# A change to a kernel

A Trainium2 kernel in raw Bass. Each change is traced through the code before it is run; then its result is given, and at the end why.

## The inputs

From the reference program:

~~~python
D_MODEL = 1024
BATCH = 1
SEQ = 4096
DEPTH = 1
DEC_BATCH = 1
DEC_SEQ = 32
PAST_LEN = 4096
CHUNK = 64
D_MIX = D_MODEL
D_A = D_MIX // 2
D_B = D_MIX - D_A
CONV_A = 3
CONV_B = 31
RMS_EPS = 1e-6
LN_EPS = 1e-5
D_IN = 4 * D_A + 3 * D_B
SPLITS = [D_A, 2 * D_A, 3 * D_A, 4 * D_A, 4 * D_A + D_B, 4 * D_A + 2 * D_B]
kernel_name = "hybrid_shortconv_conformerconv_stream_step"
_drawn_inputs = setup_inputs
def setup_inputs(seed: int = 0) -> dict:
    key = jax.random.key(seed)
    ks = jax.random.split(key, 14)
    f32 = jnp.float32
    return {
        "x_prompt": jax.random.normal(ks[0], (BATCH, SEQ, D_MODEL), f32),
        "x_sample": jax.random.normal(ks[1], (DEC_BATCH, DEC_SEQ, D_MODEL), f32),
        "state_conv_a": jax.random.normal(ks[2], (DEPTH, DEC_BATCH, CONV_A - 1, D_A), f32),
        "state_conv_b": 0.5 * jax.random.normal(ks[3], (DEPTH, DEC_BATCH, CONV_B - 1, D_B), f32),
        "norm_g": 1.0 + 0.02 * jax.random.normal(ks[4], (DEPTH, D_MODEL), f32),
        "w_in": jax.random.normal(ks[5], (DEPTH, D_MODEL, D_IN), f32) * D_MODEL ** -0.5,
        "conv_a_w": jax.random.normal(ks[6], (DEPTH, CONV_A, D_A), f32) * CONV_A ** -0.5,
        "conv_b_w": jax.random.normal(ks[7], (DEPTH, CONV_B, D_B), f32) * CONV_B ** -0.5,
        "conv_b_bias": 0.02 * jax.random.normal(ks[8], (DEPTH, D_B), f32),
        "ln_b_g": 1.0 + 0.02 * jax.random.normal(ks[9], (DEPTH, D_B), f32),
        "ln_b_b": 0.02 * jax.random.normal(ks[10], (DEPTH, D_B), f32),
        "w_out": jax.random.normal(ks[11], (DEPTH, D_MIX, D_MODEL), f32) * D_MIX ** -0.5,
        "final_norm_g": 1.0 + 0.02 * jax.random.normal(ks[12], (D_MODEL,), f32),
    }
def setup_inputs(seed=0):
    import zlib
    import numpy as np
    out = dict(_drawn_inputs(seed))
    spreads = {}
    factors = {'conv_b_bias': 6.37, 'ln_b_g': 8.0, 'ln_b_b': 8.0, 'final_norm_g': 2.888}
    for name, (base, spread) in spreads.items():
        noise = np.random.default_rng([zlib.crc32(name.encode()), seed]).standard_normal(out[name].shape)
        drawn = base * np.exp(spread * noise) if base else spread * noise
        out[name] = __import__('jax').numpy.asarray(drawn.astype(out[name].dtype))
    for name, factor in factors.items():
        out[name] = (out[name] * factor).astype(out[name].dtype)
    return out
~~~

## The kernel

This version passes the check below. Parts that the changes do not touch are left out, as marked.

~~~python
import concourse.bass as bass
from concourse import mybir
from contextlib import ExitStack
F32 = mybir.dt.float32
F32R = mybir.dt.float32r
I32 = mybir.dt.int32
ALU = mybir.AluOpType
ACT = mybir.ActivationFunctionType
P = 128
D = 1024
KC = D // P
DA = 512
JT = DA // P
# ... lines 14 to 16 left out
RMS_EPS, LN_EPS = 1e-6, 1e-5
RMS_SCALE = D ** -0.5
# ... lines 19 to 24 left out
STAT_ROWS = TB // STAT_COLS
HALF = KC // 2
# ... lines 27 to 34 left out
II, III = G14, 4 * G14
PRODUCTS = 7 * (III - II)
# ... lines 37 to 44 left out
FIRST_TILES = [(n, t) for b in range(2) for n in range(2) for t in (2 * b, 2 * b + 1)]
TILE_AT = {nt: c + 1 for c, nt in enumerate(FIRST_TILES + [(n, t) for n in range(2, G14) for t in range(4)])}
# ... lines 47 to 111 left out
    before, after, end = {}, {}, {}
    for n in range(PERIODS):
        quota = tap_quota(n)
        before[n], after[n] = [], []
        for part, limit in ((before[n], min(4, quota)), (after[n], quota)):
# ... lines 117 to 128 left out
OB = 512
RT = OB // P
OBLOCKS = SEQ // OB
LN_OPS = 18
SAMPLE_ROWS = SEQ // P
RSQRT_SEED = 1597463007.0
ACC_BANK, STAT_BANK = 6, 7
FIRST_BANK = [7, 6]
HI_ORDER = [0, 1, 3, 2, 4, 5, 6]
def build_program(nc, A):
    ctx = ExitStack()
    with ctx:
        def sb(name, shape, dt=F32, scope=ctx):
            return scope.enter_context(nc.sbuf_tensor(name, shape, dt))
# ... lines 143 to 146 left out
        def sem(name):
            return ctx.enter_context(nc.semaphore(name))
# ... lines 149 to 153 left out
        ident = sb("ident", [P, P])
# ... lines 155 to 157 left out
        bias_b = sb("conv_b_bias_sb", [P, JT])
        wa = sb("conv_a_taps", [P, JT, KA])
        hist_b = sb("hist_b", [P, JT, HB])
        hist_a = sb("hist_a", [P, JT, HA])
        v_carry = sb("v_carry", [P, JT, HB])
        u_carry = sb("u_carry", [P, JT, HA])
        ln_g = sb("ln_g", [P, JT])
        ln_b = sb("ln_b", [P, JT])
# ... lines 166 to 171 stand in the diff
        ssq = sb("row_mean_sq", [P, 2])
        mean_sq = sb("row_mean_sq_eps", [P, 2])
        rstd = sb("rstd", [P, 2])
        early = ExitStack()
        v = sb("v", [P, 2, VW], F32, early)
        acc = sb("conv_b_out", [P, 944], F32, early)
        sets = sb("sets", [P, 2, 4, TB], F32, early)
        ca = sb("conv_a_acc", [P, 2 * TB], F32, early)
# ... lines 180 to 193 left out
        tb_split, tb = sb_two("ln_tmp_b", [P, 2, OB])
# ... lines 195 to 199 left out
        cb = [cb0, cb1]
        MIX = [mix1, mix2]
        MIX_F32 = [mix1_f32, mix2_f32]
        ps = ctx.enter_context(nc.psum_tensor("ps", [P, 8, 512], F32))
# ... lines 204 to 223 left out
        def wait_chunks_free(eng, g):
            if g >= 2:
                eng.wait_ge(tile_done, TILE_AT[g - 2, 3])
# ... lines 227 to 236 left out
        def out_pair(s):
            return ps[:, 2 * s:2 * s + 2, :].rearrange("p b t -> p (b t)")
        def slot_of(q):
            return (q + 4) % 9
# ... lines 241 to 247 stand in the diff
            slot = late_slot(r)
            return 16 * (len([q for q in range(PRODUCTS) if slot_of(q) == slot])
                         + len([x for x in range(r + 1) if late_slot(x) == slot]))
        def late_after(p):
            return next((r for r in range(p + 1, 4 * G14) if late_slot(r) == late_slot(p)), None)
        def late_split(n, part):
            g = n - III
# ... lines 255 to 261 left out
        ready0 = sem("pool_consts_ready")
# ... lines 263 to 269 left out
        x01_lo = sem("x01_lo")
# ... lines 271 to 288 left out
        w_lo_w = sem("w_lo_of_weights")
# ... lines 290 to 294 left out
        tile_done = sem("tile_done")
        product_done = sem("product_done")
        half_done = sem("half_tile_done")
# ... lines 298 to 325 left out
        ln_var_hi = sem("ln_square_sum_hi")
        ln = sem("ln_steps")
# ... lines 328 to 333 stand in the diff
        b_hi = sem("mixed_b_hi")
        out_done = sem("rows_multiplied")
# ... lines 336 to 345 left out
        def wait_tile(eng, n, t):
            if unit(n) == 0:
                eng.wait_ge(tile_done, TILE_AT[n, t])
            elif unit(n) == 4:
                eng.wait_ge(half_done, 4 * (n - III) + 2 * t + 2)
            else:
                eng.wait_ge(product_done, product(n, P4))
        def wait_evacuated(eng, n, t):
            if kind(n) == "zz" or t in (0, 2):
                eng.wait_ge(act_made, ACT_AT[n, TILE_QUARTER[t]])
            else:
                eng.wait_ge(dve_made, DVE_AT[n, F2[kind(n)] + ("1" if t == 1 else "2")])
# ... lines 358 to 379 left out
        def wait_d_free(eng, n):
            m = n - 2
            if m >= II:
                eng.wait_ge(c22_made, min(m, III - 1) - II + 1)
# ... lines 384 to 409 left out
        def x_slot_free(eng, w, i):
            if w == 1:
                if i < 3:
                    eng.wait_ge(tile_done, 4 * (II - 1))
# ... lines 414 to 416 left out
                    eng.wait_ge(w_lo_w, 2 * G14)
                else:
                    eng.wait_ge(tile_done, 4 * (II - 1) + (2 if i < 5 else 4))
# ... lines 420 to 433 left out
        def row_tiles(L):
            if is_last(L):
                return [(SAMPLE_ROWS, 0, SAMPLE)]
            return [(RT * L + r, r % 2, P) for r in range(RT)]
        def more(L, ahead):
# ... lines 439 to 446 stand in the diff
            else:
                eng.wait_ge(cb_in[s], 8 * (L - s))
        def wait_mix(eng, first, arrived, L, s):
            if isinstance(L, int) and L == 0:
# ... lines 451 to 455 left out
        def _(sp):
# ... lines 457 to 464 left out
            def load_row(w, r):
                if w == 1 and r == 0:
                    sp.wait_ge(w_sum, 8)
                    sp.wait_ge(w_lo_w, 4)
# ... lines 469 to 471 left out
            def load_st(w, x):
                if w == 1:
                    sp.wait_ge(x01_lo, 8)
# ... lines 475 to 483 left out
            def spread_rstd(w, b):
# ... lines 485 to 487 left out
                sp.dma_start(spread[:, 0:TB], rstd_d[:, at:at + TB].to_broadcast([P, TB])).then_inc(x_spread, 16)
# ... lines 489 to 503 left out
            def load_w(g):
                if g >= 2:
                    done = 1 if g == 2 else g
                    sp.wait_ge(w_sum, 4 * done)
                    sp.wait_ge(w_lo_w, 2 * done)
                for f in range(2):
                    src = A["w_in"][weight_tiles(g)[f]].rearrange("p (c m) -> p c m", c=2)
                    sp.dma_start(raw_weights(g, f), src).then_inc(w_in[f][g % 2], 16)
            def store_forms(g):
                dst = forms_d[g].rearrange("p (c l m) -> p c l m", c=8, l=2)
                sp.wait_ge(w_lo_w, 2 * g + 2)
# ... lines 515 to 521 left out
            def load_form(q):
# ... lines 523 to 527 left out
                if 5 <= q < 9:
                    sp.wait_ge(tile_done, 4 * II)
# ... lines 530 to 532 left out
            def load_late(r):
                if r < 9:
                    sp.wait_ge(product_done, PRODUCTS + r - 8)
                else:
                    sp.wait_ge(half_done, late_before(r) + 1)
# ... lines 538 to 581 left out
            def load_wo(e):
                if e == 0:
                    sp.wait_ge(product_done, PRODUCTS)
# ... lines 585 to 589 left out
            def first_loads(g, half):
# ... lines 591 to 604 left out
                if g == 10 and half == 0:
                    sp.wait_ge(half_done, 40)
                if g in (10, 11):
                    load_first(cb1, conv_d, 1, j, first_cb[1])
            def load_cb(L, s):
                sp.wait_ge(ln, ln_event(L - 2, LN_OPS))
                w = ln_width(L)
                src = conv_d.rearrange("(j p) t -> p j t", p=P)[:, :, bass.ds(ln_cols(L), w)]
                sp.dma_start(cb[s][:, :, 0:w], src).then_inc(cb_in[s], 16)
            def load_mix(L, s):
                if not isinstance(L, int) or L >= 2:
                    sp.wait_ge(out_done, RT * (L - 1))
# ... lines 617 to 619 left out
                    sp.dma_start(MIX_F32[s][:, 0, at:at + JT, 0:w], src).then_inc(arrived[s], 16)
            for x in range(2):
# ... lines 622 to 635 stand in the diff
                prepare_x(n, True)
                store_convs(n)
                spill(n - 1)
                prepare_x(n, False)
                if n + 2 < II:
                    load_w(n + 2)
# ... lines 642 to 697 left out
            sp.wait_ge(half_done, 4 * G14)
# ... lines 699 to 702 left out
            sp.dma_start(fgain[:, :], A["final_norm_g"].to_broadcast([P, D])).then_inc(fg_in, 16)
# ... lines 704 to 714 left out
            sp.wait_ge(y_out[1], 16 * (SEQ // P // 2))
        @block.gpsimd
# ... lines 717 to 726 stand in the diff
                pool.wait_ge(h_sumsq, count)
                pool.tensor_tensor(mean_sq[0:rows, r:r + 1], ssq[0:rows, r:r + 1], eps[0:rows, :],
                                   ALU.add).then_inc(h_ms, 1)
                pool.wait_ge(h_ms, count)
                pool.tensor_tensor(rstd[0:rows, r:r + 1], mean_sq[0:rows, r:r + 1],
                                   minus_half[0:rows, :], ALU.pow).then_inc(h_rstd, 1)
            def x_row_rstd(b, count):
                cols = slice(STAT_COLS * b, STAT_COLS * (b + 1))
                pool.wait_ge(x_ms, count)
                need(pool, rstd_out, 16 * (count - 4))
                pool.tensor_tensor(x_rs[0:STAT_ROWS, cols], x_var[0:STAT_ROWS, cols],
                                   minus_half[0:STAT_ROWS, :].to_broadcast([STAT_ROWS, STAT_COLS]),
                                   ALU.pow).then_inc(x_rstd, 1)
            def x_mean_square(w, b):
                cols = slice(STAT_COLS * b, STAT_COLS * (b + 1))
                pool.wait_ge(row_sq, 8 * (w - 1) + STAT_COLS * (b + 1))
                pool.tensor_tensor(x_var[0:STAT_ROWS, cols], x_sq_sum[0:STAT_ROWS, cols],
                                   eps[0:STAT_ROWS, :].to_broadcast([STAT_ROWS, STAT_COLS]), ALU.add).then_inc(x_ms, 1)
            def x_scale(w, e):
                pool.wait_ge(x_gain, 16 * (w - 1) + e + 1)
                pool.wait_ge(x_spread, 16 * stat_count(w, e // KC))
                part = st[:, e // HALF, e % HALF, :]
                pool.tensor_tensor(part, part, spread[:, 0:TB], ALU.mult).then_inc(x_scaled, 1)
# ... lines 750 to 809 left out
            def second_block(n):
# ... lines 811 to 815 left out
                if kind(n) == "ga":
                    pool.wait_ge(act_made, ACT_AT[n, "B"])
                    pool.tensor_tensor(v[:, q % 2, HB + TB:HB + 2 * TB], second, sets[:, s, QB, :],
                                       ALU.mult).then_inc(pool_made, 1)
                if kind(n) == "hc":
                    pool.wait_ge(summed, 2 * (n - II) + 2)
                    pool.tensor_tensor(u[:, HA + TB:HA + 2 * TB], second, sets[:, s, QB, :],
                                       ALU.mult).then_inc(pool_made, 1)
                if kind(n) == "bz":
                    pool.wait_ge(dve_made, DVE_AT[period_of("hc", uu, q), "t2"])
                    pool.tensor_tensor(ca[:, TB:2 * TB], ca[:, TB:2 * TB], second, ALU.mult).then_inc(pool_made, 1)
# ... lines 827 to 842 left out
                                   ALU.add).then_inc(c22_made, 1)
            def sums(L, s):
# ... lines 845 to 851 stand in the diff
                pool.tensor_tensor(ta[:, 0, 0:w], ta[:, 0, 0:w], ta[:, 1, 0:w], ALU.add).then_inc(ln_sum, 1)
            def sum_low(L):
                w = ln_width(L)
                pool.wait_ge(ln_sum_hi, L + 1)
                pool.tensor_tensor(ta_split[:, 0, 0:w], ta[:, 0, 0:w], ta_split[:, 1, 0:w].bitcast(F32),
                                   ALU.subtract).then_inc(ln_sum_lo, 1)
            def a_low(L, s):
                w = ln_width(L)
# ... lines 860 to 873 stand in the diff
            for n in range(1, II):
                edges(n - 1)
# ... lines 876 to 880 left out
            for n in range(II, III):
# ... lines 882 to 889 left out
            for n in range(III, PERIODS):
                g = n - III
                if n == III:
# ... lines 893 to 895 left out
                carry(n - 1)
                if g == 5:
# ... lines 898 to 915 stand in the diff
                    if r == 1 and more(L, 2):
                        sums(L + 2, s)
                        sum_low(L + 2)
            run_steps(pool, step)
        @block.scalar
        def _(act):
            def first_square(b, h):
                act.wait_ge(st_in[2 * b + h], 16)
                act.activation(first_squares[b][:, HALF * h:HALF * (h + 1), :], st[:, 2 * b + h, :, :], ACT.Square,
                               scale=RMS_SCALE).then_inc(first_sq, 1)
            def first_mean_square(b):
                act.wait_ge(first_stat, b + 1)
                act.activation(x_var[0:STAT_ROWS, STAT_COLS * b:STAT_COLS * (b + 1)], first_stats(b), ACT.Identity,
                               bias=eps[0:STAT_ROWS, :]).then_inc(x_ms, 1)
# ... lines 930 to 934 left out
            def times_gain(w, e):
# ... lines 936 to 938 left out
                part = st[:, x, e % HALF, :]
                act.activation(part, part, ACT.Copy, scale=gain[:, k:k + 1]).then_inc(x_gain, 1)
# ... lines 941 to 963 left out
            def first_x_high(b, r):
                act.wait_ge(x01_scaled, KC * b + 2 * r + 2)
                act.activation(standing_x(b, 0, 2 * r, 2 * r + 2), st[:, 2 * b + r // 2, 2 * (r % 2):2 * (r % 2) + 2, :],
                               ACT.Copy).then_inc(x01_hi, 1)
# ... lines 968 to 977 left out
            def x8_high(r):
                act.wait_ge(x_scaled, 48 + 4 * (r // 2) + 4)
                act.wait_ge(product_done, product(III - 1, P1))
# ... lines 981 to 983 left out
            def evacuate(n, t):
                if t % 2 and kind(n) != "zz":
                    return
                wait_tile(act, n, t)
                (wait_a_free, wait_d_free, wait_b_free, wait_c_free)[t](act, n)
                act.activation(sets[:, n % 2, QUARTER[TILE_QUARTER[t]], :], ps[:, bank_of(n, t), 0:TB],
                               FUNC[kind(n)]).then_inc(act_made, 1)
            def copy(n, i, quarter, copied):
                bank = set_banks(n)[0 if i == P5 else 2]
                act.wait_ge(product_done, product(n, i))
                act.activation(sets[:, n % 2, quarter, :], ps[:, bank, 0:TB], ACT.Copy).then_inc(copied, 1)
# ... lines 995 to 1012 left out
            def mixed_a_high(L, s):
                w = ln_width(L)
                wait_mix(act, first_oa, oa_in, L, s)
                if isinstance(L, int) and L == 0:
                    act.wait_ge(half_done, 45)
                act.activation(MIX[s][:, 1, 0:JT, 0:w], MIX_F32[s][:, 0, 0:JT, 0:w],
                               ACT.Copy).then_inc(a_hi, 1)
            def squares(L, s):
                w = ln_width(L)
                act.wait_ge(ln, ln_event(L, 1))
                act.activation(tb[:, :, 0:w], cb[s][:, 0:2, 0:w], ACT.Square).then_inc(ln_sq, 1)
                act.wait_ge(ln_mean, L + 1)
                act.activation(ta[:, :, 0:w], cb[s][:, 2:4, 0:w], ACT.Square).then_inc(ln_sq, 1)
            def sum_high(L):
                w = ln_width(L)
                act.wait_ge(ln_sum, 2 * L + 2)
                act.activation(ta_split[:, 1, 0:w], ta[:, 0, 0:w], ACT.Copy).then_inc(ln_sum_hi, 1)
            def var_high(L):
# ... lines 1031 to 1036 stand in the diff
                for j in range(JT):
                    act.activation(cb[s][:, j, 0:w], cb[s][:, j, 0:w], ACT.Silu, scale=ln_g[:, j:j + 1],
                                   bias=ln_b[:, j:j + 1]).then_inc(ln_silu, 1)
# ... lines 1040 to 1067 stand in the diff
                    evacuate(n, 0)
                    evacuate(n, 1)
                if last_unit:
# ... lines 1071 to 1124 left out
            for n in range(III, PERIODS):
                g = n - III
                for r in late_split(n, 0):
                    late_high(r)
                if n == III:
                    gate_in_place(n - 1)
                if g == 5:
# ... lines 1132 to 1155 stand in the diff
                               accum_out=ssq[0:rows, s:s + 1]).then_inc(h_sumsq, 1)
            def step(L, s):
# ... lines 1158 to 1164 stand in the diff
                    if more(L, 2) and r == 1:
                        sum_high(L + 2)
            run_steps(act, step)
        @block.vector
        def _(dve):
            def first_sums(b):
                sq = first_squares[b]
                for h in range(2):
                    dve.wait_ge(first_sq, 2 * b + h + 1)
                    a = HALF * h
                    dve.tensor_tensor(sq[:, a:a + 2], sq[:, a:a + 2], sq[:, a + 2:a + 4], ALU.add).then_inc(first_sum, 1)
                dve.wait_ge(first_sum, 4 * b + 2)
# ... lines 1177 to 1200 stand in the diff
                                      ALU.subtract).then_inc(w_lo_w, 1)
            def form_sum(w, step):
                if step == 0:
                    x_slot_free(dve, w, P5)
                    dve.wait_ge(x_scaled, 16 * w)
                    dve.tensor_tensor(xf_f32[:, P5, HALF:, :], st[:, 2, :, :], st[:, 0, :, :],
# ... lines 1207 to 1225 left out
            def x8_low(h):
                dve.wait_ge(x8_hi, 2 * h + 2)
                dve.wait_ge(product_done, product(III - 1, P5))
# ... lines 1229 to 1231 left out
            def first_tile_sums(n):
# ... lines 1233 to 1235 left out
                dve.tensor_tensor(sets[:, s, QA, :], ps[:, b2, 0:TB], sets[:, s, QA, :], ALU.add).then_inc(summed, 1)
                dve.wait_ge(copied_b, n - II + 1)
                dve.wait_ge(product_done, product(n, P3))
                dve.tensor_tensor(sets[:, s, QB, :], ps[:, b3, 0:TB], sets[:, s, QB, :], ALU.add).then_inc(summed, 1)
# ... lines 1240 to 1245 left out
            def finish(n):
                {"ga": make_v, "hc": conv_a, "bz": gate_a, "zz": lambda n: None}[kind(n)](n)
# ... lines 1248 to 1252 left out
            def multiply_in(n, dst, sample_at, at):
# ... lines 1254 to 1257 left out
                if unit(n) == 0:
                    dve.tensor_tensor(dst[:, sample_at:sample_at + SAMPLE], ps[:, bank, S0:P0], a[:, S0:P0],
                                      ALU.mult).then_inc(dve_made, 1)
                    dve.tensor_tensor(dst[:, at:at + BLK0], ps[:, bank, P0:TB], a[:, P0:TB],
                                      ALU.mult).then_inc(dve_made, 1)
                    first_tile_made(n, "B")
                    wait_tile(dve, n, 3)
                    dve.tensor_tensor(dst[:, at + BLK0:at + BLK0 + TB], ps[:, second_bank(n, 3), 0:TB],
                                      sets[:, s, QB, :], ALU.mult).then_inc(dve_made, 1)
                else:
                    dve.tensor_tensor(dst[:, at:at + TB], ps[:, bank, 0:TB], a, ALU.mult).then_inc(dve_made, 1)
# ... lines 1269 to 1272 left out
            def conv_a(n):
# ... lines 1274 to 1289 left out
                dve.tensor_scalar(ca[:, 0:w], u[:, 0:w], wa[:, j, 0:1], None, ALU.mult).then_inc(dve_made, 1)
                for k in range(1, KA):
                    after(n, f"t{k - 1}")
                    dve.scalar_tensor_tensor(ca[:, 0:w], u[:, k:k + w], wa[:, j, k:k + 1], ca[:, 0:w],
                                             ALU.mult, ALU.add).then_inc(dve_made, 1)
            def gate_a(n):
# ... lines 1296 to 1299 left out
                if uu == 0:
                    c = HA + SAMPLE
                    dve.tensor_tensor(ca[:, 0:SAMPLE], ps[:, bank, S0:P0], ca[:, 0:SAMPLE],
                                      ALU.mult).then_inc(dve_made, 1)
                    dve.tensor_tensor(ca[:, c:c + BLK0], ps[:, bank, P0:TB], ca[:, c:c + BLK0],
                                      ALU.mult).then_inc(dve_made, 1)
                    wait_tile(dve, n, 3)
                    dve.tensor_tensor(ca[:, c + BLK0:c + BLK0 + TB], ps[:, second_bank(n, 3), 0:TB],
                                      ca[:, c + BLK0:c + BLK0 + TB], ALU.mult).then_inc(dve_made, 1)
# ... lines 1309 to 1311 left out
                    dve.tensor_tensor(pair[:, S0:P0], ca[:, 0:SAMPLE], pair[:, S0:P0], ALU.mult).then_inc(dve_made, 1)
                    dve.tensor_tensor(pair[:, P0:2 * TB], ca[:, c:c + BLK0 + TB], pair[:, P0:2 * TB],
                                      ALU.mult).then_inc(dve_made, 1)
                    return
                w = CA_W[uu]
                dve.tensor_tensor(ca[:, 0:TB], ps[:, bank, 0:TB], ca[:, 0:TB], ALU.mult).then_inc(dve_made, 1)
# ... lines 1318 to 1322 left out
                dve.tensor_tensor(pair, ca[:, 0:w], pair, ALU.mult).then_inc(dve_made, 1)
            def tap(job, k):
                uu, j = job // JT, job % JT
                w = ACC_W[uu]
                window, part = v[:, job % 2, k:k + w], acc_ps[:, 0:w]
# ... lines 1328 to 1343 left out
            def chained(L, k, instruction):
                need(dve, ln, ln_event(L, k - 1))
                instruction().then_inc(ln, 1)
            def centre(L, s):
                w = ln_width(L)
                dve.wait_ge(ln_mean, L + 1)
                mean = ps[:, STAT_BANK, 0:w].unsqueeze(1).to_broadcast([P, JT, w])
                chained(L, 1, lambda: dve.tensor_tensor(cb[s][:, :, 0:w], cb[s][:, :, 0:w], mean, ALU.subtract))
            def square_sums(L, s):
                w = ln_width(L)
                dve.wait_ge(ln_sq, 2 * L + 2)
                chained(L, 2, lambda: dve.tensor_tensor(tb[:, :, 0:w], tb[:, :, 0:w], ta[:, :, 0:w], ALU.add))
# ... lines 1356 to 1368 stand in the diff
                for k in range(3):
                    chained(L, 7 + 3 * k, lambda: dve.scalar_tensor_tensor(t, y, -0.5, y, ALU.mult, ALU.mult))
                    chained(L, 8 + 3 * k, lambda: dve.scalar_tensor_tensor(t, var, LN_EPS, t, ALU.add, ALU.mult))
                    chained(L, 9 + 3 * k, lambda: dve.scalar_tensor_tensor(y, t, 1.5, y, ALU.add, ALU.mult))
                yb = y.unsqueeze(1).to_broadcast([P, JT, w])
                chained(L, 16, lambda: dve.tensor_tensor(cb[s][:, :, 0:w], cb[s][:, :, 0:w], yb, ALU.mult))
            def gate(L, s):
# ... lines 1376 to 1378 left out
                chained(L, 17, lambda: dve.tensor_tensor(cb[s][:, :, 0:w], cb[s][:, :, 0:w],
                                                         MIX_F32[s][:, 0, JT:, 0:w], ALU.mult))
            def b_low(L, s):
                w = ln_width(L)
# ... lines 1383 to 1405 stand in the diff
                    form_sum(1, 1)
                    form_sum(1, 2)
# ... lines 1408 to 1410 left out
            for n in range(II, III):
# ... lines 1412 to 1455 left out
            def finish_rows(R, s, rows):
                dve.wait_ge(h_rstd, R + 1)
                dve.scalar_tensor_tensor(hrow[0:rows, s, :], hrow[0:rows, s, :], rstd[0:rows, s:s + 1],
                                         fgain[0:rows, :], ALU.mult, ALU.mult).then_inc(y_done, 1)
            def step(L, s):
                tiles = row_tiles(L)
                n1, o = not is_last(L), 1 - s
                if n1:
                    centre(L + 1, o)
                if not (isinstance(L, int) and L == 0):
# ... lines 1466 to 1481 stand in the diff
                    finish_rows(*tiles[1])
                    add_residual(*tiles[2])
                if n1:
                    b_low(L + 1, o)
                if len(tiles) > 1:
                    finish_rows(*tiles[2])
                    add_residual(*tiles[3])
# ... lines 1489 to 1495 stand in the diff
        def _(pe):
            def split_product(out, terms, start=True, stop=True, goes_on=False):
                mm = None
                for x, (ahi, alo, bhi, blo) in enumerate(terms):
                    pe.matmul(out, ahi, bhi, start=(start and x == 0), stop=False, skip_group_check=goes_on)
                    pe.matmul(out, ahi, blo, start=False, stop=False, skip_group_check=goes_on)
                    mm = pe.matmul(out, alo, bhi, start=False, stop=(stop and x == len(terms) - 1),
                                   skip_group_check=goes_on)
                return mm
            def first_statistics(b):
                pe.wait_ge(first_sum, 4 * b + 4)
                sq = first_squares[b][:, 0, :].rearrange("p (r c) -> p c r", c=STAT_COLS)
                for c in range(STAT_COLS):
                    mm = pe.matmul(first_stats(b)[:, c:c + 1], sq[:, c, :], ones[:, :], start=True, stop=True)
                mm.then_inc(first_stat, 1)
            def first_rstd(b):
                pe.wait_ge(x_rstd, b + 1)
                to = ps[:, FIRST_BANK[b], 0:TB].rearrange("p (r c) -> p c r", c=STAT_COLS)
                for c in range(STAT_COLS):
                    col = STAT_COLS * b + c
                    mm = pe.matmul(to[:, c, :], x_rs[0:STAT_ROWS, col:col + 1].to_broadcast([STAT_ROWS, P]),
                                   ident[0:STAT_ROWS, 0:STAT_ROWS], start=True, stop=True)
                mm.then_inc(first_spread, 1)
# ... lines 1519 to 1539 stand in the diff
                if i == P1:
                    if n < II + 2:
# ... lines 1542 to 1565 left out
                pe.wait_ge(ring_in[slot_of(q)], weights_in(q))
# ... lines 1567 to 1571 left out
            def late_tile(n, t):
                g = n - III
                if g == 0:
                    pe.wait_ge(summed, 2 * (III - 2 - II) + 2 - t)
                elif g == 1 and t == 0:
                    wait_evacuated(pe, III - 2, 1)
                elif g == 1:
                    pe.wait_ge(summed, 2 * (III - 1 - II) + 2)
                elif g == 2 and t == 0:
                    pe.wait_ge(summed, 2 * (III - 1 - II) + 1)
                elif g == 2:
                    wait_evacuated(pe, III - 1, 1)
                else:
                    wait_evacuated(pe, n - 3, t)
                for h in range(2):
# ... lines 1587 to 1592 left out
                    split_product(ps[:, bank_of(n, t), 0:TB], terms, h == 0, h == 1).then_inc(half_done, 1)
            def channel_mean(L, split, done):
                w, dst = ln_width(L), ps[:, STAT_BANK, :]
# ... lines 1596 to 1598 left out
                pe.wait_ge(ln_sum_lo, L + 1)
                channel_mean(L, ta_split, ln_mean)
# ... lines 1601 to 1615 stand in the diff
            for n in range(III, PERIODS):
                if n == III + 7:
# ... lines 1618 to 1625 stand in the diff
                pe.wait_ge(a_lo, L + 1)
                pe.wait_ge(ln, ln_event(L, LN_OPS))
                need(pe, h_done, R - 1)
                mx = MIX[s]
                for half_d in range(2):
                    cols = slice(512 * half_d, 512 * half_d + 512)
                    terms = []
                    for e in range(KC):
                        terms.append((mx[:, 1, e, P * r:P * (r + 1)], mx[:, 0, e, P * r:P * (r + 1)],
                                      wo[:, e, 0, cols], wo[:, e, 1, cols]))
                    mm = split_product(ps[:, 2 * rs + half_d, :], terms)
# ... lines 1637 to 1648 stand in the diff
            pe.wait_ge(wo_lo, KC)
            run_steps(pe, step)
# ... lines 1651 to 1695 left out
~~~

## The check

Each version is built for the chip and then run in the instruction-level simulator with its race detector on. The run must end, and the outputs must be finite and agree with the reference within bounds. A version can fail by a data race, a semaphore race, a deadlock, NaN or inf, wrong values, a read of memory that it has not written, or a refusal by the build. The simulator fills memory that was never written with NaN and refuses most reads of bytes that still belong to an earlier tile.

## Change 1, to the kernel above

~~~diff
--- before.py
+++ after.py
@@ -166,6 +166,9 @@
         minus_half = sb("minus_half", [P, 1])
         eps = sb("rms_eps", [P, 1])
         ones = sb("ones", [P, 1])
+        ln_eps = sb("ln_eps", [P, 1])
+        var_cols = sb("ln_var_columns", [P, RT])
+        rstd_cols = sb("ln_rstd_columns", [P, RT])
         x_sq_sum = sb("x_mean_square", [P, 2 * STAT_COLS])
         x_var = sb("x_mean_square_eps", [P, 2 * STAT_COLS])
         x_rs = sb("x_rstd_columns", [P, 2 * STAT_COLS])
@@ -241,7 +244,7 @@
         def weights_in(q):
             return 16 * (q // 9 + 1)
         def late_slot(r):
-            return slot_of(PRODUCTS + r) if r < 45 else (1, 2, 5, 6, 7, 8)[(r - 45) % 6]
+            return slot_of(PRODUCTS + r) if r < 45 else (1, 5, 6, 7, 8, 2)[(r - 45) % 6]
         def late_before(r):
             return max(p for p in range(r) if late_slot(p) == late_slot(r))
         def late_weights_in(r):
@@ -328,6 +331,9 @@
         ln_mean = sem("ln_mean")
         ln_sq = sem("ln_squares")
         ln_var = sem("ln_var")
+        ln_cols_sum = sem("ln_columns_summed")
+        ln_cols_var = sem("ln_columns_var")
+        ln_cols_rstd = sem("ln_columns_rstd")
         ln_silu = sem("ln_silu")
         a_hi = sem("mixed_a_hi")
         a_lo = sem("mixed_a_lo")
@@ -439,8 +445,12 @@
             return not (isinstance(L, int) and L + ahead > OBLOCKS)
         def is_last(L):
             return isinstance(L, int) and L == OBLOCKS
+        def short_ln(L):
+            return isinstance(L, int) and L < 2
         def ln_event(L, k):
-            return LN_OPS * L + k
+            if short_ln(L):
+                return 6 * L + min(k, 3) + max(k - 15, 0)
+            return LN_OPS * (L - 2) + 12 + k
         def wait_cb(eng, L, s):
             if isinstance(L, int) and L < 2:
                 eng.wait_ge(first_cb[s], 16 * JT)
@@ -622,14 +632,14 @@
                 src = A["xT"][0, :, x].rearrange("p (k t) -> p k t", t=TB)
                 sp.dma_start(st[:, x, :, :], src).then_inc(st_in[x], 16)
             sp.dma_start(gain[:, :], A["norm_g"]).then_inc(gain_in, 16)
-            load_w(0)
-            load_w(1)
             for x in range(2, 4):
                 src = A["xT"][1, :, x % 2].rearrange("p (k t) -> p k t", t=TB)
                 sp.dma_start(st[:, x, :, :], src).then_inc(st_in[x], 16)
-            load_w(2)
+            load_w(0)
+            load_w(1)
             for dst, src in consts:
                 sp.dma_start(dst, src).then_inc(const_in, 16)
+            load_w(2)
             store_forms(0)
             store_forms(1)
             for n in range(1, II):
@@ -717,10 +727,11 @@
         def _(pool):
             pool.memset(ones[:, :], 1.0).then_inc(ready0, 1)
             pool.memset(eps[:, :], RMS_EPS).then_inc(ready0, 1)
+            pool.memset(ln_eps[:, :], LN_EPS).then_inc(ready0, 1)
             pool.memset(minus_half[:, :], -0.5).then_inc(ready0, 1)
             pool.memset(mean_w_f32[:, :], 1.0 / DA).then_inc(ready0, 1)
             pool.memset(ident[:, :], 0.0).then_inc(ready0, 1)
-            pool.wait_ge(ready0, 5)
+            pool.wait_ge(ready0, 6)
             pool.affine_select(out=ident[:, :], in_=ident[:, :], compare_op=ALU.not_equal, fill=1.0,
                                base=0, pattern=[[-1, P]], channel_multiplier=1).then_inc(ready0, 1)
             def row_rstd(r, rows, count):
@@ -845,7 +856,7 @@
                 w = ln_width(L)
                 wait_cb(pool, L, s)
                 if not isinstance(L, int) or L >= 1:
-                    pool.wait_ge(ln, ln_event(L - 1, 16))
+                    pool.wait_ge(ln, ln_event(L - 1, 3 if short_ln(L - 1) else 16))
                 pool.tensor_tensor(ta[:, :, 0:w], cb[s][:, 0:2, 0:w], cb[s][:, 2:4, 0:w],
                                    ALU.add).then_inc(ln_sum, 1)
                 pool.wait_ge(ln_sum, 2 * L + 1)
@@ -860,14 +871,19 @@
                 pool.wait_ge(a_hi, L + 1)
                 pool.tensor_tensor(MIX[s][:, 0, 0:JT, 0:w], MIX_F32[s][:, 0, 0:JT, 0:w],
                                    MIX[s][:, 1, 0:JT, 0:w].bitcast(F32), ALU.subtract).then_inc(a_lo, 1)
+            def column_rstd(L):
+                pool.wait_ge(ln_cols_var, L + 1)
+                pool.tensor_tensor(rstd_cols[:, :], var_cols[:, :], minus_half[:, :].to_broadcast([P, RT]),
+                                   ALU.pow).then_inc(ln_cols_rstd, 1)
             def out_weight_low(e):
                 pool.wait_ge(wo_hi, e + 1)
                 pool.tensor_tensor(wo[:, e, 1, :], wo_f32[:, e, 1, :], wo[:, e, 0, :].bitcast(F32),
                                    ALU.subtract).then_inc(wo_lo, 1)
             x_row_rstd(0, 1)
+            x_row_rstd(1, 2)
             pool.wait_ge(x01_lo, 4)
             weight_sums(0)
-            x_row_rstd(1, 2)
+            pool.wait_ge(x01_lo, 8)
             sums_low(0)
             weight_sums(1)
             sums_low(1)
@@ -898,18 +914,22 @@
                     sum_low(0)
                 if g == 13:
                     a_low(0, 0)
+                    sum_low(1)
                 for part in range(3):
                     for r in late_split(n, part):
                         late_low(r)
+                    if part == 0 and g == 10:
+                        column_rstd(0)
+                    if part == 0 and g == 12:
+                        sums(1, 1)
                     if part == 1 and 1 <= g <= KC:
                         out_weight_low(g - 1)
                 if g == 4:
                     sums(0, 0)
-                if g == 13:
-                    sums(1, 1)
-                    sum_low(1)
             def step(L, s):
                 for r, (R, rs, rows) in enumerate(row_tiles(L)):
+                    if r == 0 and short_ln(L + 1):
+                        column_rstd(L + 1)
                     row_rstd(rs, rows, R + 1)
                     if r == 0 and more(L, 1):
                         a_low(L + 1, 1 - s)
@@ -1031,6 +1051,10 @@
                 w = ln_width(L)
                 act.wait_ge(ln, ln_event(L, 3))
                 act.activation(tb_split[:, 1, 0:w], tb[:, 0, 0:w], ACT.Copy).then_inc(ln_var_hi, 1)
+            def column_var(L):
+                act.wait_ge(ln_cols_sum, L + 1)
+                act.activation(var_cols[:, :], ps[:, STAT_BANK, 0:RT], ACT.Identity, scale=1.0 / DA,
+                               bias=ln_eps[:, :]).then_inc(ln_cols_var, 1)
             def silus(L, s):
                 w = ln_width(L)
                 act.wait_ge(ln, ln_event(L, 16))
@@ -1040,28 +1064,32 @@
             def mixed_b_high(L, s):
                 w = ln_width(L)
                 act.wait_ge(ln, ln_event(L, 17))
+                if isinstance(L, int) and L == 0:
+                    act.wait_ge(half_done, 51)
                 act.activation(MIX[s][:, 1, JT:, 0:w], cb[s][:, :, 0:w], ACT.Copy).then_inc(b_hi, 1)
             first_square(0, 0)
             first_square(0, 1)
+            first_square(1, 0)
+            first_square(1, 1)
+            act.wait_ge(ready0, 7)
+            first_mean_square(0)
             weight_high(0, 0)
             weight_high(0, 1)
-            act.wait_ge(ready0, 6)
-            first_mean_square(0)
-            for r in range(4):
-                first_x_high(0, r)
+            first_x_high(0, 0)
+            first_mean_square(1)
+            first_x_high(0, 1)
             weight_high(1, 0)
             weight_high(1, 1)
-            first_square(1, 0)
-            first_square(1, 1)
+            first_x_high(0, 2)
+            first_x_high(0, 3)
             evacuate(0, 0)
-            first_mean_square(1)
+            for r in range(4):
+                first_x_high(1, r)
             weight_high(0, 2)
             weight_high(0, 3)
-            for r in range(4):
-                first_x_high(1, r)
+            evacuate(0, 2)
             weight_high(1, 2)
             weight_high(1, 3)
-            evacuate(0, 2)
             for n in range(1, II):
                 last_unit = n == II - 1
                 if n == 1:
@@ -1132,24 +1160,22 @@
                     sum_high(0)
                 if g == 12:
                     mixed_a_high(0, 0)
+                    silus(0, 0)
+                if g == 10:
+                    column_var(0)
                 if g == 13:
-                    silus(0, 0)
+                    mixed_b_high(0, 0)
+                    sum_high(1)
                 evacuate(n, 0)
                 for r in late_split(n, 1):
                     late_high(r)
                 if 1 <= g <= KC:
                     out_weight_high(g - 1)
-                if g == 13:
-                    mixed_b_high(0, 0)
                 evacuate(n, 1)
                 for r in late_split(n, 2):
                     late_high(r)
                 if g == 7:
                     squares(0, 0)
-                if g == 8:
-                    var_high(0)
-                if g == 13:
-                    sum_high(1)
             def row_square_out(R, s, rows):
                 act.wait_ge(h_done, R + 1)
                 act.activation(out_pair(2)[0:rows, :], hrow[0:rows, s, :], ACT.Square, scale=RMS_SCALE,
@@ -1158,7 +1184,10 @@
                 for r, tile in enumerate(row_tiles(L)):
                     if r == 0 and more(L, 1):
                         squares(L + 1, 1 - s)
-                        var_high(L + 1)
+                        if short_ln(L + 1):
+                            column_var(L + 1)
+                        else:
+                            var_high(L + 1)
                     row_square_out(*tile)
                     if more(L, 1) and r < 3:
                         (mixed_a_high, silus, mixed_b_high)[r](L + 1, 1 - s)
@@ -1177,24 +1206,24 @@
                 dve.tensor_tensor(sq[:, 0:2], sq[:, 0:2], sq[:, HALF:HALF + 2], ALU.add).then_inc(first_sum, 1)
                 dve.wait_ge(first_sum, 4 * b + 3)
                 dve.tensor_tensor(sq[:, 0:1], sq[:, 0:1], sq[:, 1:2], ALU.add).then_inc(first_sum, 1)
-            def first_x_scale(b):
+            def first_x_scale(b, ks=range(KC)):
                 dve.wait_ge(gain_in, 16)
                 dve.wait_ge(first_spread, b + 1)
-                for k in range(KC):
+                for k in ks:
                     if k % HALF == 0:
                         dve.wait_ge(st_in[2 * b + k // HALF], 16)
                     part = st[:, 2 * b + k // HALF, k % HALF, :]
                     dve.scalar_tensor_tensor(part, part, gain[:, k:k + 1], ps[:, FIRST_BANK[b], 0:TB],
                                              ALU.mult, ALU.mult).then_inc(x01_scaled, 1)
-            def first_x_low(b):
-                for r in range(4):
+            def first_x_low(b, rs=range(4)):
+                for r in rs:
                     dve.wait_ge(x01_hi, 4 * b + r + 1)
                     dve.tensor_tensor(standing_x(b, 1, 2 * r, 2 * r + 2),
                                       st[:, 2 * b + r // 2, 2 * (r % 2):2 * (r % 2) + 2, :],
                                       standing_x(b, 0, 2 * r, 2 * r + 2).bitcast(F32),
                                       ALU.subtract).then_inc(x01_lo, 1)
-            def weights_low(g):
-                for f in range(2):
+            def weights_low(g, fs=range(2)):
+                for f in fs:
                     dve.wait_ge(w_hi_w, 2 * g + f + 1)
                     dve.tensor_tensor(chunks(g, 2 * f, 2 * f + 2)[:, :, 1, :], raw_weights(g, f),
                                       chunks(g, 2 * f, 2 * f + 2)[:, :, 0, :].bitcast(F32),
@@ -1356,13 +1385,17 @@
                 chained(L, 3, lambda: dve.tensor_tensor(tb[:, 0, 0:w], tb[:, 0, 0:w], tb[:, 1, 0:w], ALU.add))
             def var_low(L, s):
                 w = ln_width(L)
-                dve.wait_ge(ln_var_hi, L + 1)
+                dve.wait_ge(ln_var_hi, L - 1)
                 chained(L, 4, lambda: dve.tensor_tensor(tb_split[:, 0, 0:w], tb[:, 0, 0:w],
                                                         tb_split[:, 1, 0:w].bitcast(F32), ALU.subtract))
             def normalise(L, s):
                 w = ln_width(L)
                 var, y, t = ps[:, STAT_BANK, 0:w], ta[:, 0, 0:w], ta[:, 1, 0:w]
                 dve.wait_ge(ln_var, L + 1)
+                if short_ln(L):
+                    yb = var.unsqueeze(1).to_broadcast([P, JT, w])
+                    chained(L, 16, lambda: dve.tensor_tensor(cb[s][:, :, 0:w], cb[s][:, :, 0:w], yb, ALU.mult))
+                    return
                 chained(L, 5, lambda: dve.tensor_scalar(y, var, LN_EPS, None, ALU.add))
                 chained(L, 6, lambda: dve.tensor_scalar(y.bitcast(I32), y.bitcast(I32), -0.5, RSQRT_SEED,
                                                         ALU.mult, ALU.add))
@@ -1383,23 +1416,29 @@
                 dve.wait_ge(b_hi, L + 1)
                 chained(L, 18, lambda: dve.tensor_tensor(MIX[s][:, 0, JT:, 0:w], cb[s][:, :, 0:w],
                                                          MIX[s][:, 1, JT:, 0:w].bitcast(F32), ALU.subtract))
-            first_ln = {7: centre, 8: square_sums, 9: var_low, 12: normalise, 13: gate}
+            first_ln = {7: centre, 8: square_sums, 11: normalise, 12: gate, 13: b_low}
             first_sums(0)
-            weights_low(0)
-            first_x_scale(0)
-            first_x_low(0)
+            first_sums(1)
+            first_x_scale(0, range(HALF))
+            weights_low(0, [0])
+            first_x_low(0, range(2))
+            weights_low(0, [1])
+            first_x_scale(0, range(HALF, KC))
+            first_x_low(0, range(2, 4))
             weights_low(1)
-            first_sums(1)
             first_x_scale(1)
             first_x_low(1)
-            dve.wait_ge(ready0, 6)
+            dve.wait_ge(ready0, 7)
             dve.tensor_copy(mean_w[:, :], mean_w_f32[:, :]).then_inc(mean_w_ready, 1)
             dve.wait_ge(const_in, 112)
             for n in range(1, II):
                 taps(TAPS_BEFORE[n])
+                if n == 1:
+                    finish(n - 1)
                 if n + 1 < II:
                     weights_low(n + 1)
-                finish(n - 1)
+                if n > 1:
+                    finish(n - 1)
                 if n == II - 1:
                     form_sum(1, 0)
                     form_low(1, P1)
@@ -1466,16 +1505,19 @@
                     finish_rows(RT * L - 1, (RT - 1) % 2, P)
                 if n1:
                     square_sums(L + 1, o)
-                if n1:
+                if n1 and not short_ln(L + 1):
                     var_low(L + 1, o)
                 add_residual(*tiles[0])
                 if n1:
-                    normalise(L + 1, o)
-                    if isinstance(L, int) and L == 0:
+                    if short_ln(L + 1):
                         dve.wait_ge(fg_in, 16)
+                    else:
+                        normalise(L + 1, o)
                     finish_rows(*tiles[0])
                 if len(tiles) > 1:
                     add_residual(*tiles[1])
+                if short_ln(L + 1):
+                    normalise(L + 1, o)
                 if n1:
                     gate(L + 1, o)
                 if len(tiles) > 1:
@@ -1489,7 +1531,6 @@
                 if not n1:
                     finish_rows(*tiles[0])
             finish(PERIODS - 1)
-            b_low(0, 0)
             taps(TAPS_LEFT)
             run_steps(dve, step)
         @block.tensor
@@ -1519,21 +1560,24 @@
             def weight_cols(chunk, k):
                 cols = slice(P * k, P * (k + 1))
                 return chunk[:, 0, cols], chunk[:, 1, cols]
-            def standing_tile(n, t):
+            def standing_part(n, t, rs):
                 b, f = t // 2, t % 2
-                if b == 0:
-                    pe.wait_ge(w_lo_w, 2 * n + f + 1)
-                if 4 * n + t >= 6:
-                    wait_evacuated(pe, *divmod(4 * n + t - 6, 4))
-                for r in range(4):
-                    if n == 0 and f == 0:
+                for r in rs:
+                    if n == 0:
                         pe.wait_ge(x01_lo, 4 * b + r + 1)
                     terms = []
                     for k in (2 * r, 2 * r + 1):
                         terms.append((*weight_cols(chunks(n, 2 * f + k // HALF, 2 * f + k // HALF + 1)[:, 0], k % HALF),
                                       standing_x(b, 0, k, k + 1)[:, 0, :], standing_x(b, 1, k, k + 1)[:, 0, :]))
                     mm = split_product(ps[:, bank_of(n, t), 0:TB], terms, r == 0, r == 3)
-                mm.then_inc(tile_done, 1)
+                if rs[-1] == 3:
+                    mm.then_inc(tile_done, 1)
+            def standing_tile(n, t):
+                if t < 2:
+                    pe.wait_ge(w_lo_w, 2 * n + t + 1)
+                if 4 * n + t >= 6:
+                    wait_evacuated(pe, *divmod(4 * n + t - 6, 4))
+                standing_part(n, t, range(4))
             def strassen_product(n, i):
                 q = 7 * (n - II) + i
                 b3, b2, b1 = set_banks(n)
@@ -1601,15 +1645,29 @@
             def var(L):
                 pe.wait_ge(ln, ln_event(L, 4))
                 channel_mean(L, tb_split, ln_var)
-            pe.wait_ge(ready0, 6)
+            def column_sums(L):
+                pe.wait_ge(ln, ln_event(L, 3))
+                for c in range(RT):
+                    mm = pe.matmul(ps[:, STAT_BANK, c:c + 1], tb[:, 0, P * c:P * (c + 1)], ones[:, :],
+                                   start=True, stop=True)
+                mm.then_inc(ln_cols_sum, 1)
+            def column_spread(L):
+                pe.wait_ge(ln_cols_rstd, L + 1)
+                for c in range(RT):
+                    mm = pe.matmul(ps[:, STAT_BANK, P * c:P * (c + 1)], rstd_cols[:, c:c + 1].to_broadcast([P, P]),
+                                   ident[:, :], start=True, stop=True)
+                mm.then_inc(ln_var, 1)
+            pe.wait_ge(ready0, 7)
             first_statistics(0)
             first_rstd(0)
-            for n, t in TILE_AT:
+            first_statistics(1)
+            first_rstd(1)
+            for rs in (range(2), range(2, 4)):
+                for t in range(2):
+                    pe.wait_ge(w_lo_w, t + 1)
+                    standing_part(0, t, rs)
+            for n, t in FIRST_TILES[2:] + [(n, t) for n in range(2, II) for t in range(4)]:
                 standing_tile(n, t)
-                if (n, t) == (0, 1):
-                    first_statistics(1)
-                if (n, t) == (1, 0):
-                    first_rstd(1)
             for n in range(II, III):
                 for i in range(7):
                     strassen_product(n, i)
@@ -1618,8 +1676,10 @@
                     pe.wait_ge(mean_w_ready, 1)
                     pe.wait_ge(taps_done, KB * 4 * JT)
                     mean(0)
+                if n == III + 10:
+                    column_sums(0)
                 if n == III + 11:
-                    var(0)
+                    column_spread(0)
                 late_tile(n, 0)
                 late_tile(n, 1)
             def rows_out(L, s, r, R, rs):
@@ -1637,12 +1697,16 @@
                 mm.then_inc(out_done, 1)
             def step(L, s):
                 n1 = not is_last(L)
-                late = 1 if isinstance(L, int) and L == 0 else 0
                 for r, (R, rs, _) in enumerate(row_tiles(L)):
-                    if n1 and r == late:
+                    if n1 and r == 0:
                         mean(L + 1)
                     rows_out(L, s, r, R, rs)
-                    if n1 and r == late:
+                    if short_ln(L + 1):
+                        if r == 0:
+                            column_sums(L + 1)
+                        if r == 1:
+                            column_spread(L + 1)
+                    elif n1 and r == 0:
                         var(L + 1)
             wait_evacuated(pe, PERIODS - 1, 0)
             wait_evacuated(pe, PERIODS - 1, 1)
~~~

### Trace

1. The diff, hunk by hunk.
- New SBUF tiles `ln_eps`, `var_cols` and `rstd_cols`. The tail of `late_slot` is permuted. Three semaphores `ln_cols_*` are added.
- `short_ln` and a new `ln_event` numbering.
- SP loads all of `st` before the weights, and the constants before `load_w(2)`.
- Pool: a sixth memset, earlier `x_row_rstd(1, 2)`, a wait `x01_lo` 8, `column_rstd`, and moved sums.
- ACT: `column_var`, a new first order, and `mixed_b_high` with `half_done` 51.
- DVE: split ranges, short `normalise`, moved `b_low`.
- PE: split standing tiles, `column_sums`, `column_spread`, no `late`.

2. `ready0`: the memsets are ones, eps, ln_eps, minus_half, mean_w and ident, so six; affine_select makes seven. The waits are 6 on Pool before the select and 7 on ACT, DVE and PE. ACT's wait for 7 precedes every use of `ln_eps`. The counts agree.

3. `ln_event`. L=0: k 1,2,3 give 1,2,3; 16,17,18 give 4,5,6. L=1: 7,8,9, then 10,11,12. L=2, k=1 gives 13, and k=18 gives 30; L=3, k=1 gives 31. `chained(L, 16)` needs `ln_event(L, 15)` = 3 or 9, the count just reached. Could a symbolic L of 1 go wrong? `ln_event(1, LN_OPS)` by the long formula is -18+12+18 = 12, equal to the short one. `load_cb(2)` needs a Python integer; its call is among the lines left out. `var_low` waits `ln_var_hi` L-1, and L=2 is the first `var_high`, value 1. `ln_var` rises by one for each short block too, so `L + 1` holds.

4. Early order, for a cycle. ACT issues four squares, then `first_mean_square(0)` needs `first_stat` 1, from `first_sum` 4. Pool gives `x_rstd` 1 and PE `first_rstd(0)`. DVE, after both `first_sums`, scales k 0..3. ACT `first_x_high(0, 0)` needs `x01_scaled` 2, then `first_mean_square(1)` needs `first_stat` 2, from `first_sum` 8, already reached. `first_rstd(1)` follows. DVE `weights_low(0, [0])` needs `w_hi_w` 1, issued before `first_x_high(0, 0)`. `first_x_low(0, range(2))` needs `x01_hi` 2. DVE k 4..7 then feeds `first_x_high(0, 2)`, which stands after `weight_high(1, 1)`, gated by a load. `evacuate(0, 0)` needs `tile_done` 1, which needs `x01_lo` 4. Only then comes `first_x_high(1, r)`. Pool waits for `x01_lo` 8 before `sums_low(0)`, and ACT's `weight_high(0, 2)` needs only `weight_sums(0)`, issued before that wait. No cycle.

5. Split tiles. PE runs (0,0) r 0..1, (0,1) r 0..1, then r 2..3 of each. The two groups sit in different tiles' banks; `start` is true only at r=0 and `stop` at r=3. `rs[-1] == 3` increments once each, in order 1, 2, matching `TILE_AT`. The rest is `FIRST_TILES[2:]` and n from 2. For n=0, t=2,3 wait for `x01_lo` 5..8; n=1 follows on the same in-order queue. The Trainium skill's TensorE page says matmuls start and complete in program order.

6. Do the moved squares or statistics clobber something? Old `first_square(1, h)` came after `first_x_high(0, *)` and both weight highs, whose results were still live, so `first_squares[1]` cannot share those bytes. `sums_low(0)` was held behind `x_row_rstd(1, 2)`; the new wait for `x01_lo` 8 is stronger. Could `first_squares[1]` share bytes with `[0]`, or `first_stats(1)` sit in bank 7 while DVE reads the spread there? Both definitions are left out. `FIRST_BANK` [7, 6] gives each block its own spread bank; nothing printed shows a conflict. This remains a risk.

7. DVE n=1: `finish(0)` now precedes `weights_low(2)`. It needs tiles (0,1), (0,3) and two ACT evacuations. `evacuate(0, 2)` needs tile_done 5 and follows `weight_high(0, 3)`, which needs only `weight_sums(0)`. No weight of g=2 is involved. `load_w(2)` waits `w_sum` 4 and `w_lo_w` 2, both reached without the constants.

8. `late_slot`. PRODUCTS = 294, so r<45 uses (r+1)%9: 36 uses 1, 37 uses 2, 40..43 use 5..8, 44 uses 0. New: 45→1, 46→5, 47→6, 48→7, 49→8, 50→2, 51→1, then 52..55→5..8. Predecessors are 36, 40, 41, 42, 43, 37, 45, 46 and so on, at least six back. Old 51..55 already had a distance of six. Slot 2 is last read by half 50, so `half_done` 51 frees it. Do the bytes of `MIX[0][:, 1, JT:]` lie on slot 2 and slots already dead only? The layout is left out; the constant 51 and the permutation match each other, since slot 2 was formerly read until 53.

9. Short LN at block 0. `square_sums` at g=8 gives ln 3. PE at g=10 runs `column_sums`, out[m] = sum over p of tb[p, 128c+m], fp32 with start on each of four columns. ACT scales by 1/DA and adds eps, reading PSUM, which is legal. Pool's pow reads and writes SBUF only. At g=11 `column_spread` multiplies a broadcast column by ident: out[m,n] = rstd[n]. Values are right. DVE g=11 normalises reading one PSUM input; ACT g=12 silus waits for 4; gate g=12 gives 5; ACT g=13 mixes; DVE g=13 `b_low` gives 6.

10. Is g=13 circular? ACT waits for `half_done` 51, PE g=12 tile 1 first half; that tile waits for evacuation of g=9 and weights of r=50. Pool `sum_low(1)` at g=13 waits for ACT `sum_high(1)`. That stalls only if r=50 were split in g=13, after its consumer's period; `late_split` is left out, and such a split would be unnatural.

11. Bank 7 and `ta` reuse: `sums(1)` now waits only for ln 3. Is `mean(1)`, overwriting bank 7, ordered after `normalise(0)` reads it? `mean(1)` waits for `ln_sum_lo` 2, from `sum_low(1)`, from `sum_high(1)`, which ACT issues after `silus(0, 0)` has waited for ln 4. Ordered. `mean(2)`: ACT issues `silus(1)`, waiting for 10, before `sum_high(2)`. Ordered too. `ta`: its last short reader is op 2, below 3; the short path writes no y or t. `tb`: `squares(1)` waits for 7, after `ln_var` 1 and hence after PE's column reads.

12. Step 0. DVE: centre, square_sums, residual 0, finish 0, residual 1, normalise, gate. PE: mean(1), rows 0, column_sums, rows 1, column_spread. Pool `column_rstd(1)` precedes `row_rstd`; its inputs need only DVE ln 9 and rows 0. `finish_rows` 0 needs `h_rstd` 1, reached after that. `column_spread` needs `ln_cols_rstd` 2. No cycle. Step 1 takes the long path, as do the later ones; on the last, `short_ln(9)` is false.

13. Weighing: counts, values and bank order close on printed lines. The riskiest new access is `mean(1)` overwriting bank 7, closed by `act.wait_ge(ln, ln_event(L, 16))` in `silus` ahead of `sum_high(1)`. What stays open is hidden layout: the bytes under `MIX` against 51, and the place of `first_stats(1)`. The forecast is a pass, with a data race as the likeliest alternative.

Verdict before the run: it passes the check (chance of passing: 77 in 100).

### Result

The version passed the check. It also gave the right result on a Trainium2 chip.

## Why change 1 passed

A near version failed with a data race:

~~~text
RaceCondition: Single-core race (core 0)
WRITE(mixed_0) without proper synchronization with prior op READ(w_ring) which is PE instruction #5524, but this WRITE is only synchronized with PE instructions through #5522.
Prior Instruction I-13611 :  PE Matmult out=[dt.float32@ps_set+1024:[[4096, 128], [1, 460]]] in=[dt.float32r@xf_set+3680:[[25760, 128], [1, 460]], dt.float32r@w_ring_set+2048:[[9216, 128], [1, 128]]] start_tensor_calc=False stop_tensor_calc=False tile_size=(128, 128) tile_position=(0, 0) 
[cut]
~~~

From that version to this one:

~~~diff
--- before.py
+++ after.py
@@ -245,5 +245,5 @@
             return 16 * (q // 9 + 1)
         def late_slot(r):
-            return slot_of(PRODUCTS + r) if r < 45 else (1, 2, 5, 6, 7, 8)[(r - 45) % 6]
+            return slot_of(PRODUCTS + r) if r < 45 else (1, 5, 6, 7, 8, 2)[(r - 45) % 6]
         def late_before(r):
             return max(p for p in range(r) if late_slot(p) == late_slot(r))
@@ -1065,4 +1065,6 @@
                 w = ln_width(L)
                 act.wait_ge(ln, ln_event(L, 17))
+                if isinstance(L, int) and L == 0:
+                    act.wait_ge(half_done, 51)
                 act.activation(MIX[s][:, 1, JT:, 0:w], cb[s][:, :, 0:w], ACT.Copy).then_inc(b_hi, 1)
             first_square(0, 0)
~~~

The weakest place is the first write of `MIX[0][:, 1, JT:]`. In the kernel before the change, `mixed_b_high(0, 0)` stood after `evacuate(n, 0)` at g=13. That call waits for `half_done` 4·13+2 = 54, so halves 0 to 53 were finished. The change moves the write ahead of that wait.

In the near version `late_slot` used (1, 2, 5, 6, 7, 8), so r=46 and r=52 both read slot 2, and r=52 is the first half of g=13. The message names a PE read at `w_ring_set+2048`. With rows of 9216 elements for nine slots, a slot is 1024 elements, so this is slot 2. PE #5524 lies two past the last ordered #5522. That fits the second matmul of r=52, with #5522 ending r=51; this match is likely, as the message prints no r.

Two places differ. The order (1, 5, 6, 7, 8, 2) gives slot 2 to r=50 last and slots 1, 5, 6, 7, 8 to r=51 to 55. `act.wait_ge(half_done, 51)` then covers halves 0 to 50. If #5522 ends r=51, the near version already ordered the write after halves 0 to 51, so the wait for 51 adds nothing to that order and the new slot order is what removes the race. The deciding rule comes from code and message: every matmul still reading the shared bytes must be finished before ACT writes. The new order alone and the wait alone were not run.

The trace in hindsight. The forecast was right. Step 8 decided it: it recounted the slots and tied slot 2, r=50 and `half_done` 51 together. It did not name the wait for 54 that the move of `mixed_b_high` gave up, and step 13 put the riskiest access at `mean(1)` on bank 7 instead. Steps 3, 6, 8 and 10 rested partly on left-out lines: the `load_cb` call, the `first_squares` and `first_stats` definitions, the layout under `MIX`, and `late_split`. The near version's message settles that `mixed_0` overlaps slot 2. The simulator pass and the right result on the chip show no failure from the open layout or from a stall at g=13.

To carry over. When a write into bytes shared with a weight ring moves ahead of another call, list the waits inside that call. Then recount which ring slot each later product reads against the semaphore value that still orders the write.
